# A change to a kernel

A Trainium2 kernel in raw Bass. Each change is traced through the code before it is run; then its result is given, and at the end why.

## The inputs

From the reference program:

~~~python
D_MODEL = 1024
BATCH = 1
SEQ = 256
DEPTH = 2
LRU_WIDTH = D_MODEL // 2
LRU_HEADS = 8
LRU_HEAD_DIM = LRU_WIDTH // LRU_HEADS
CONV_WIDTH = 4
LRU_C = 8.0
RWKV_WIDTH = D_MODEL // 2
RWKV_HEAD_DIM = 64
RWKV_HEADS = RWKV_WIDTH // RWKV_HEAD_DIM
DECAY_LORA = 64
AAA_LORA = 64
GATE_LORA = 128
RWKV_IN = 3 * RWKV_WIDTH + DECAY_LORA + AAA_LORA + GATE_LORA
EVEN_IN = 2 * LRU_WIDTH + RWKV_IN
GN_EPS = 64e-5
DIFF_HEAD_DIM = 64
DIFF_HEADS = D_MODEL // (2 * DIFF_HEAD_DIM)
DIFF_V_DIM = 2 * DIFF_HEAD_DIM
QKV_DIM = 2 * DIFF_HEADS * 2 * DIFF_HEAD_DIM + DIFF_HEADS * DIFF_V_DIM
ROPE_DIM = DIFF_HEAD_DIM // 4
ROPE_THETA = 500000.0
Q_BLOCK = 128
FFN_DIM = 2816
N_EXPERTS = 8
TOP_K = 2
EXPERT_DIM = 3584
RMS_EPS = 1e-6
F32 = jnp.float32
GRID_W = 64
CTX_LEN = 256
QBLK = 128
ROPE_THETA_2 = 10000.0
EPS = 1e-6
POOL_GROUPS = 4
POOL_CH = 64
POOL_DIM = POOL_GROUPS * POOL_CH
POOL_WINDOWS = (2, 4, 8, 16)
HEAD_DIM = 64
GQA_HEADS = 12
GQA_KV_HEADS = 4
MLA_HEADS = 8
MLA_V = 64
def setup_inputs(seed=0):
    out = dict(first_inputs(seed))
    for name, value in second_inputs(seed + 1).items():
        if name != "x":
            out[name + "_2"] = value
    return out
def setup_inputs(seed=0):
    import zlib
    import numpy as np
    out = dict(_drawn_inputs(seed))
    spreads = {}
    factors = {'e_gate_a_b': 8.0,
     'e_gate_x_b': 8.0,
     'e_k_k': 4.963,
     'e_k_a': 2.825,
     'e_gn_w': 3.714,
     'e_gn_b': 3.824,
     'o_k_norm': 3.162,
     'o_lambda_q1': 2.693,
     'o_subln': 3.998,
     'ctx_2': 3.295,
     'l0_ada_b_2': 4.057,
     'l0_norm_mix_2': 5.975,
     'l0_norm_ffn_2': 2.684,
     'l0_pool_scale_2': 5.824,
     'l0_q_gain_2': 8.0,
     'l0_k_gain_2': 8.0,
     'l1_ada_b_2': 4.533,
     'l1_norm_mix_2': 8.0,
     'l1_norm_ffn_2': 2.964,
     'l1_mla_q_a_gain_2': 8.0,
     'l1_mla_kv_a_gain_2': 8.0,
     'l1_mla_w_uq_2': 4.619,
     'l1_mla_q_gain_2': 8.0,
     'l1_mla_k_gain_2': 8.0,
     'l1_na_q_gain_2': 8.0,
     'l1_na_k_gain_2': 8.0,
     'l1_na_rpb_2': 40.765}
    for name, (base, spread) in spreads.items():
        noise = np.random.default_rng([zlib.crc32(name.encode()), seed]).standard_normal(out[name].shape)
        drawn = base * np.exp(spread * noise) if base else spread * noise
        out[name] = jnp.asarray(drawn.astype(out[name].dtype))
    for name, factor in factors.items():
        out[name] = (out[name] * factor).astype(out[name].dtype)
    return out
~~~

## The kernel

This version passes the check below. Parts that the changes do not touch are left out, as marked.

~~~python
import math
import numpy as np
import concourse.bass as bass
from concourse import mybir
from contextlib import ExitStack
P = 128
D = 1024
KD = D // P
T = 256
NT = T // P
F_FFN = 2816
N_EXP = 8
F_EXP = 3584
RING = 4
SLOT = 3 * D
# ... lines 16 to 48 left out
CAP = P
# ... lines 50 to 77 left out
def program(nc, x_in, ctx_in, pos_in, pack_in, const_in, band_in, bias_in, stream_in, out):
# ... lines 79 to 85 left out
    MUL, ADD, SUB, MAX, MIN = ALU.mult, ALU.add, ALU.subtract, ALU.max, ALU.min
    ctx = ExitStack()
    with ctx:
        def sb(name, cols, dt=f32):
            return ctx.enter_context(nc.sbuf_tensor(name, [P, cols], dt))
        with nc.sbuf_tensor("ring", [P, RING * SLOT], f32) as ring:
# ... lines 92 to 110 left out
        psum = ctx.enter_context(nc.psum_tensor("psum", [P, 8, 512], f32))
        sems = {}
        def sem(name):
            if name not in sems:
                sems[name] = ctx.enter_context(nc.semaphore(name))
            return sems[name]
# ... lines 117 to 128 left out
        def vec(name, i=0, n=1):
            o = PACK[name][0] + i
            return pack[:, o:o + n]
# ... lines 132 to 138 left out
        slot_of = [ring[:, r * SLOT:(r + 1) * SLOT] for r in range(RING)]
# ... lines 140 to 145 left out
        O_XN, O_HT, O_W = 0, 2048, 6144
# ... lines 147 to 149 left out
        def step(eng, ins, name):
            ins.then_inc(sem(name), 1)
            counts[name] = counts.get(name, 0) + 1
            eng.wait_ge(sem(name), counts[name])
# ... lines 154 to 179 left out
        def tokens_root_act(act, n):
            act.wait_ge(sem("x_squares"), squares[0])
            act.activation(inv_rms[:, 0:n], ss[:, 0:n], ACT.Sqrt, scale=1.0 / D, bias=eps_col).then_inc(sem("rms_out"), 1)
# ... lines 183 to 191 left out
        def norm_dve(dve, k, src, gain, shift, off, meanwhile=None, summed=False, xn=xn, rstd_ctx=None, bank=0, rooted=False, shared=False):
# ... lines 193 to 234 left out
        def first_low_dve(dve, gain, hi, lo):
            for half in range(2):
                dve.wait_ge(sem("x_hi"), half + 1)
                for c in range(4 * half, 4 * half + 4):
                    ins = dve.scalar_tensor_tensor(lo[:, c, :], chunk_ps(c), gain(c), hi[:, c, :].bitcast(f32), MUL, SUB)
                ins.then_inc(sem("x_lo"), 1)
            dve.sem_inc(sem("norm_half"), 1)
            dve.sem_inc(sem("norm_hT"), 1)
# ... lines 243 to 288 left out
        def idle_pe(pe, n, bank=7, cols=512):
            for _ in range(n):
                pe.matmul(psum[:, bank, 0:cols], ident, cst("mask4")[:, 0:cols], start=True, stop=True)
# ... lines 292 to 299 left out
        O_SPLIT = 11264
        w_hi, w_lo = [parts(O_SPLIT + i * 4 * D, 4 * D, "p (b n) -> p b n", b=2) for i in range(2)]
        d_hi, d_lo = [parts(O_SPLIT + (8 + 4 * i) * D, 4 * D, "p (b n) -> p b n", b=4)
                      for i in range(2)]
        x_hi, x_lo = [parts(o, 2048, "p (k t) -> p k t", k=KD) for o in (0, 27648)]
# ... lines 305 to 314 left out
        def gate_up_pe(pe, f, at, i, rest=None):
            r, turn, blk = at
            s, n, b = f["name"], f["n"], i % 2
            pe.wait_ge(sem(s + "_w_lo"), blk + 1)
            if i >= 2:
                pe.wait_ge(sem(s + "_h"), blk - 1)
            for part in range(2):
                for k in range(KD):
# ... lines 323 to 325 left out
                    if rest and part == 0 and k == KD // 2:
                        pe.wait_ge(sem("x_lo"), rest)
# ... lines 328 to 331 left out
        def down_pe(pe, f, at, i, first, last, marks=False):
            r, turn, blk = at
            s, b, tiles = f["name"], i % 2, f["n"] // P
            pe.wait_ge(sem(s + "_h"), blk + 1)
            pe.wait_ge(f["used"][r], turn + 1)
            for j in range(tiles):
                for hf in range(2):
                    dst = psum[:, f["bank"] - 2 * tiles + 2 * j + hf, :]
# ... lines 340 to 347 left out
        def blocks_pe(pe, f, ph, t0, b0, nb, spread, rest=None):
# ... lines 349 to 366 left out
        def split_act(act, f, at, i, first=0, end=3):
            r, turn, blk = at
            if first == 0:
                act.wait_ge(f["ready"][r], turn * 16 + 16)
# ... lines 371 to 375 left out
            if i >= 4 or f.get("ahead"):
                act.wait_ge(sem(f["name"] + "_dn"), blk - 3 + f.get("ahead", 0))
            act.activation(d_hi[:, i % 4, :], slot_of[r][:, 2 * D:3 * D], ACT.Copy).then_inc(sem(f["name"] + "_w_hi"), 1)
        def silu_act(act, f, at, i):
            r, turn, blk = at
            s, b = f["name"], i % 2
            act.wait_ge(sem(s + "_gu"), blk + 1)
            if i >= 2:
                act.wait_ge(sem(s + "_h"), blk - 1)
# ... lines 385 to 400 left out
        def split_dve(dve, f, at, i, first=0, end=3):
            r, turn, blk = at
            for part in range(first, end):
                o = part * D
                hi, lo = [w[:, (i + turn_by) % 2, o:o + D] if part < 2 else d[:, i % 4, :]
                          for w, d, turn_by in ((w_hi, d_hi, 0), (w_lo, d_lo, f["lo_turn"]))]
                dve.wait_ge(sem(f["name"] + "_w_hi"), blk * 3 + (part + 1))
                ins = dve.tensor_tensor(lo, slot_of[r][:, o:o + D], hi.bitcast(f32), SUB)
                if part == 1:
                    ins.then_inc(sem(f["name"] + "_w_lo"), 1)
                elif part == 2:
                    ins.then_inc(f["used"][r], 1)
        def hidden_dve(dve, f, at, i):
            r, turn, blk = at
            s, n, b = f["name"], f["n"], i % 2
            dve.wait_ge(sem(s + "_silu"), blk + 1)
# ... lines 417 to 419 left out
            dve.wait_ge(sem(s + "_h_hi"), blk + 1)
            dve.tensor_tensor(f["h_lo"][:, b, :], f["h"][:, b, :], f["h_hi"][:, b, :].bitcast(f32), SUB)\
               .then_inc(sem(s + "_h"), 1)
        def blocks_dve(dve, f, ph, t0, b0, nb, spread):
            def at(i, it=0):
                return place(ph, t0, b0, i, it)
            def stage(i, it=0):
                hidden_dve(dve, f, at(i, it), i)
                if i + 2 < nb:
                    split_dve(dve, f, at(i + 2, it), i + 2)
# ... lines 430 to 439 left out
        swiglu = blocks("ffn", T, 4, O_W, w_ready, w_used, x_hi, x_lo)
        def ffn_at(name, q, i):
            return place(FIRST[name] % RING, FIRST[name] // RING, q * NB_FFN, i, 0)
        def ffn_pe(pe, q, name, spread=None, f=swiglu, rest=None):
            n0 = FIRST[name]
            pe.wait_ge(sem("x_lo"), q + (2 if q else 1))
            blocks_pe(pe, f, n0 % RING, n0 // RING, q * NB_FFN, NB_FFN, spread, rest)
        def first_ffn_act(act, gain):
            own, nxt = ffn_at("e_ffn", 0, 0), ffn_at("e_ffn", 0, 1)
            act.activation(eps_root, eps_col, ACT.Sqrt)
            for j, cols in ((0, slice(0, 1)), (1, slice(1, 2 * NT))):
# ... lines 451 to 456 left out
                act.activation(inv_rms[:, cols], ss[:, cols], ACT.Sqrt, scale=1.0 / D, bias=eps_col)\
                   .then_inc(sem("rms_out"), 1)
                if j == 0:
                    split_act(act, swiglu, own, 0, 0, 1)
            split_act(act, swiglu, own, 0, 1, 2)
            rows_hi_act(act, 1, gain, x_hi, "x_hi")
            split_act(act, swiglu, own, 0, 2, 3)
# ... lines 464 to 470 stand in the diff
                if ready:
                    act.wait_ge(sem(("norm_half", "norm_hT")[half]), ready)
                act.activation(f["x_hi"][:, ks, :], hT[:, ks, T * cond:T * cond + T], ACT.Copy).then_inc(sem("x_hi"), 1)
        def ffn_x_lo_dve(dve, f, q, cond):
            for half in range(2):
                ks = slice(4 * half, 4 * half + 4)
                dve.wait_ge(sem("x_hi"), 2 * q + half + 1)
                ins = dve.tensor_tensor(f["x_lo"][:, ks, :], hT[:, ks, T * cond:T * cond + T],
                                        f["x_hi"][:, ks, :].bitcast(f32), SUB)
# ... lines 480 to 487 stand in the diff
                meanwhile()
            blocks_dve(dve, f, n0 % RING, n0 // RING, q * NB_FFN, NB_FFN, spread)
# ... lines 490 to 504 left out
        def out_tile_pe(pe, n0, lhs, j, first, last):
            for hfs in ((0,), (1,)) if last else ((0, 1),):
                for k in range(KD):
# ... lines 508 to 510 left out
                    w = slot_of[n % RING]
# ... lines 512 to 526 left out
        def split_out(name, lhs, hi, lo, xh, xl, piece0):
            whi, wlo = [parts(o, 7 * D, "p (k n) -> p k n", k=7) for o in (hi, lo)]
            x_hi, x_lo = [parts(o, 2048, "p (k t) -> p k t", k=KD) for o in (xh, xl)]
            return {"n0": FIRST[name], "lhs": lhs, "hi": whi, "lo": wlo, "xh": x_hi, "xl": x_lo, "piece0": piece0}
        def out_weights(f, k):
            return slot_of[(f["n0"] + k // 3) % RING][:, (k % 3) * D:(k % 3) * D + D]
# ... lines 533 to 621 left out
        def ada_act(act):
            act.wait_ge(sem("head_in"), 32)
            act.activation(scT, vec("cond", 0, 16), ACT.Silu).then_inc(sem("small_act"), 1)
# ... lines 625 to 649 left out
        def ada_rows_dve(dve):
            slot_used(dve, ada_slot(0, ADA_SLOTS - 1))
            dve.wait_ge(sem("ada_rows"), 1)
            step(dve, dve.tensor_tensor(ada_rows[0], ada_rows[0], psum[:, 6, 0:COLS], ADD), "ada_rows")
# ... lines 654 to 713 left out
        def e_x_dve(dve):
            for half in range(2):
                ks = slice(4 * half, 4 * half + 4)
# ... lines 717 to 727 left out
        def e_steps_dve(dve, i0, i1):
            for i in range(i0, i1):
                src, hi, lo = e_step(i)
                dve.wait_ge(sem("piece_hi"), 2 + i + 1)
                dve.tensor_tensor(lo, src, hi.bitcast(f32), SUB).then_inc(sem("piece_lo"), 1)
# ... lines 733 to 894 left out
        def lru_gelu_act(act):
            act.wait_ge(sem("pool_out"), 1)
            act.activation(gelu, gelu, ACT.Sigmoid, scale=2.0 * math.sqrt(2.0 / math.pi)).then_inc(sem("lru_act"), 1)
# ... lines 898 to 954 left out
        def rwkv_in_act(act):
# ... lines 956 to 976 left out
            act.activation(t4, t4, ACT.Exp, scale=-1.0).then_inc(sem("rw_act"), 1)
# ... lines 978 to 1295 left out
        def split_proj(tag, name, widths, tiles, n, hi, lo, x, piece0, done, turn=0, mm0=0):
# ... lines 1297 to 1313 left out
        def piece_dve(dve, f, i):
            src, hi, lo = piece(f, i)
            dve.wait_ge(sem("piece_hi"), f["piece0"] + i + 1)
            dve.tensor_tensor(lo, src, hi.bitcast(f32), SUB).then_inc(sem("piece_lo"), 1)
# ... lines 1318 to 1333 left out
                b, tiles = 4 * ((s + f["turn"]) % 2), f["tiles"][s]
# ... lines 1335 to 1490 left out
        def diff_act(act):
# ... lines 1492 to 1498 left out
            act.activation(dQT, psum[:, 0:4, :].rearrange("p b (c t) -> p (b c) t", c=2), ACT.Copy)\
               .then_inc(sem("q_fm"), 1)
            act.wait_ge(sem("heads_tr"), 2)
            act.activation(dKT[:, 4:8, :], psum[:, 6:8, :].rearrange("p b (c t) -> p (b c) t", c=2), ACT.Copy)\
               .then_inc(sem("q_fm"), 1)
            def exps(n):
# ... lines 1505 to 1508 left out
                for i in range(2):
                    ins = act.activation(dP[:, u, i, 0:w], psum[:, b + i, 0:w], ACT.Exp, bias=d_mx[:, b + i:b + i + 1],
                                         scale=0.125, accum_out=d_rs[:, b + i:b + i + 1])
# ... lines 1512 to 1541 left out
        def diff_pe(pe):
# ... lines 1543 to 1552 left out
            pe.wait_ge(sem("q_fm"), 2)
# ... lines 1554 to 1567 left out
            def turn(n):
# ... lines 1569 to 1613 left out
        xe = ar(6144, KD * CAP, "p (k s) -> p k s", k=KD)
# ... lines 1615 to 1622 left out
        before = tables[:, 0:P]
# ... lines 1624 to 1628 left out
        xe_hi, xe_lo = [parts(27648 + D * i, D, "p (k s) -> p k s", k=KD) for i in range(2)]
# ... lines 1630 to 1635 left out
        PAIRS = NB_EXP // 2
# ... lines 1637 to 1661 left out
        def moe_at(v, p):
            return 2 * (p % 2), v * G_EXP + p // 2, v * PAIRS + p
# ... lines 1664 to 1673 left out
        def moe_gather_pe(pe, v):
            pe.wait_ge(sem("moe_pick"), v + 1)
            for half in range(2):
# ... lines 1677 to 1679 left out
                ins.then_inc(sem("moe_gather"), 1)
        def moe_gate_up_pe(pe, at, first=False):
            r, turn, pair = at
            for k in range(KD):
                if first and k % 4 == 0:
                    pe.wait_ge(sem("moe_xe"), k // 4 + 1)
# ... lines 1686 to 1689 left out
                elif k == 4:
                    pe.wait_ge(e_used[r], turn + 1)
# ... lines 1692 to 1718 left out
        def moe_down_pe(pe, at, p):
            r, turn, pair = at
            pe.wait_ge(sem("moe_h"), pair + 1)
            pe.wait_ge(e_used[r + 1], turn + 1)
# ... lines 1723 to 1753 left out
            S(dve.tensor_tensor(router, router, vec("o_ln_ffn", 0, 8).unsqueeze(2).to_broadcast([P, KD, N_EXP]), MUL))
# ... lines 1755 to 1758 left out
        def route_act(act):
# ... lines 1760 to 1764 left out
            act.activation(inv_rms[:, 0:1], ss[:, 0:1], ACT.Sqrt, scale=1.0 / D, bias=eps_col).then_inc(sem("rms_out"), 1)
# ... lines 1766 to 1776 left out
            act.activation(inv_rms[:, 1:2], ss_rest, ACT.Sqrt, scale=1.0 / D, bias=root_bias).then_inc(sem("rms_out"), 1)
# ... lines 1778 to 1798 left out
        def route_dve(dve):
# ... lines 1800 to 1820 left out
            moe_split_lo(dve, moe_at(0, 0), 0, 0, 1)
            route_choice_dve(dve, 1)
            best = top.rearrange("p (j e) -> p e j", j=NT)
            S(dve.tensor_tensor(gts[:, 2:4], best[:, 1, :], best[:, 0, :], SUB))
# ... lines 1825 to 1830 left out
            S(dve.tensor_scalar(over, psum[:, 7, 16:24], float(CAP), None, ALU.is_gt))
# ... lines 1832 to 1840 left out
        def moe_pe(pe):
# ... lines 1842 to 1850 left out
            pe.matmul(psum[:, 7, 8:24].rearrange("p (a e) -> p a e", a=2), cst("ones"),
                      sel[:, :, 0].unsqueeze(1).to_broadcast([P, 2, N_EXP]), start=True, stop=False)
            route_logits_pe(pe, 1)
            first_sum(1, 1)
            idle_pe(pe, 1, 5, 256)
            pe.wait_ge(sem("moe_choice"), 2)
            pe.matmul(psum[:, 7, 8:16], before, sel[:, :, 1], start=False, stop=False)
            pe.matmul(psum[:, 7, 16:24], cst("ones"), sel[:, :, 1], start=False, stop=True).then_inc(sem("moe_routed"), 1)
# ... lines 1859 to 1864 stand in the diff
            moe_gate_up_pe(pe, moe_at(0, 1))
            pe.wait_ge(sem("moe_tables"), 1)
            def visit(v, more):
                for p in range(PAIRS):
                    if p > 0 and (p + 1 < PAIRS or more):
                        if p + 1 == PAIRS:
                            pe.wait_ge(sem("moe_xe"), v + 3)
                        moe_gate_up_pe(pe, moe_at(v, p + 1))
                    moe_down_pe(pe, moe_at(v, p), p)
# ... lines 1874 to 1879 left out
                    if p + 1 < PAIRS:
                        moe_transpose_pe(pe, moe_at(v, p + 1), p + 1, chunks_at(p + 1) if more else (),
                                         () if more else ctx_parts_at(p + 1), more)
                if more:
                    moe_transpose_pe(pe, moe_at(v, PAIRS), 0)
                    moe_gate_up_pe(pe, moe_at(v, PAIRS + 1))
# ... lines 1886 to 1895 left out
                                        stop=not more)
                    if not more:
                        ins.then_inc(sem("moe_sum"), 1)
# ... lines 1899 to 1908 stand in the diff
                src = piece_of(r, q)
                if q == 0:
                    act.wait_ge(e_ready[r], turn * 32 + 32)
                if q == 4:
                    act.wait_ge(e_ready[r + 1], turn * 32 + 32)
                if q < 4:
                    if free:
                        act.wait_ge(sem("moe_gu"), 4 * pair + (q - 3))
                    dst = steps_of(wp_hi[:, 0, :], 2 * q, 2)
                else:
                    act.wait_ge(sem("moe_dn"), 2 * pair + (q - 7 + AHEAD))
                    dst = d_hi[:, 2 * (p % 2) + q - 4, :]
                act.activation(dst, src, ACT.Copy).then_inc(sem("moe_w_hi"), 1)
        def moe_stage_act(act, at, nxt, p, chunks=(), ctx_parts=(), out=None, xe_next=False, between=None):
            if nxt is not None:
                moe_split_act(act, nxt, p + 1, 0, 3)
            act.wait_ge(sem("moe_gu"), 4 * at[2] + 4)
            act.activation(e_silu.rearrange("p (b n) -> p b n", b=2), gate_up[:, :, 0, :], ACT.Silu).then_inc(sem("moe_silu"), 1)
            if xe_next:
                act.activation(xe_hi, xe, ACT.Copy).then_inc(sem("moe_xe_hi"), 1)
            if nxt is not None:
                moe_split_act(act, nxt, p + 1, 3, 5)
            if out is not None:
                moe_out_act(act, out)
            if between:
                between()
            act.wait_ge(sem("moe_tr"), at[2] + 1)
            spare = [psum[:, 7, 2 * P:3 * P], psum[:, 7, 3 * P:4 * P]]
            for src, k in zip(spare, chunks):
                act.activation(xe[:, k, :], src, ACT.Copy, scale=vec("o_ln_ffn", k))
            for src, (c, j) in zip(spare, ctx_parts):
                act.activation(hT[:, c, T + j * P:T + j * P + P], src, ACT.Identity,
                               bias=mod[0][:, c, 1:2], scale=ge(0, 0, 1, c))
            act.activation(eh_hi, psum[:, 7, 0:2 * P].rearrange("p (b t) -> p b t", b=2), ACT.Copy)\
               .then_inc(sem("moe_h_hi"), 1)
            if nxt is not None:
                moe_split_act(act, nxt, p + 1, 5, 6)
        def moe_out_act(act, v):
            act.wait_ge(sem("moe_dn"), v * NB_EXP + (NB_EXP + AHEAD))
            for hf in range(2):
                act.activation(oute_hi[:, hf, :], psum[:, 4 + hf, :], ACT.Copy, scale=gate_s)\
                   .then_inc(sem("moe_out_act"), 1)
        def moe_act(act):
            route_act(act)
            moe_split_act(act, moe_at(0, 0), 0, 1, 3, False)
            act.wait_ge(sem("moe_choice"), 3)
            act.activation(gates[:, 0:2], gts[:, 2:4], ACT.Sigmoid, scale=-1.0)
            act.activation(gates[:, 2:4], gts[:, 2:4], ACT.Sigmoid).then_inc(sem("small_act"), 1)
            act.activation(junk[:, 0:2], cst("freq")[:, 0:2], ACT.Silu)
            n_more = moe_more(act)
# ... lines 1959 to 1965 stand in the diff
                    moe_stage_act(act, moe_at(v, p), moe_at(v, p + 1) if more or p + 1 < PAIRS else None, p,
                                  chunks_at(p) if more else (), () if more else ctx_parts_at(p),
                                  xe_next=more and p + 1 == PAIRS,
                                  between=(lambda: l0_piece_act(act, 0)) if not more and p + 1 == PAIRS else None)
                    if not more and p == CTX_AT + KD:
                        act.activation(l0_x[1][0], hT[:, :, T:2 * T], ACT.Copy).then_inc(sem("l0_x_hi"), 1)
                if more:
                    moe_stage_act(act, moe_at(v, PAIRS), moe_at(v, PAIRS + 1), 0, out=v)
# ... lines 1974 to 1978 left out
            visit(n_more, False)
        def moe_pool(pool):
# ... lines 1981 to 1986 stand in the diff
            n_more = moe_more(pool)
            pool.wait_ge(sem("moe_rows_in"), 16)
# ... lines 1989 to 2000 left out
        def moe_pick_dve(dve, v, j):
            at = visit_col(v, j)
# ... lines 2003 to 2018 stand in the diff
                src = piece_of(r, q)
                hi, lo = [steps_of(w[:, 0, :], 2 * q, 2) if q < 4 else d[:, 2 * (p % 2) + q - 4, :]
                          for w, d in ((wp_hi, d_hi), (wp_lo, d_lo))]
                eng.wait_ge(sem("moe_w_hi"), 6 * pair + (q + 1))
                ins = eng.tensor_tensor(lo, src, hi.bitcast(f32), SUB)
# ... lines 2024 to 2027 left out
        def moe_stage_dve(dve, at, nxt, p, out=None, xe_next=None, index=False):
            if nxt is not None:
# ... lines 2030 to 2036 stand in the diff
            if out is not None:
                moe_out_dve(dve, out)
# ... lines 2039 to 2049 left out
        def moe_out_dve(dve, v):
            for hf in range(2):
                dve.wait_ge(sem("moe_out_act"), 2 * v + (hf + 1))
                ins = dve.scalar_tensor_tensor(oute_lo[hf], psum[:, 4 + hf, :].rearrange("p (k t) -> p k t", k=2), gate_s,
                                               oute_hi[:, hf, :].bitcast(f32).rearrange("p (k t) -> p k t", k=2), MUL, SUB)
            ins.then_inc(sem("moe_out_dve"), 1)
        def moe_weights_pool(pool):
# ... lines 2057 to 2060 left out
            S(pool.tensor_tensor(gap, first, second, SUB))
# ... lines 2062 to 2067 left out
        def moe_more_visits_pool(pool):
# ... lines 2069 to 2073 left out
            S(pool.tensor_tensor(rank, rank, over, SUB))
# ... lines 2075 to 2084 left out
        def moe_more_values_pool(pool):
# ... lines 2086 to 2088 left out
            for dst, src in ((vsel, sel), (vpos, pos), (vwgt, wgt)):
                for n in range(extra):
                    own = which_tmp[:, 0:NT, :]
                    S(pool.tensor_tensor(own, which[:, n, :].unsqueeze(1).to_broadcast([P, NT, N_EXP]),
# ... lines 2093 to 2095 left out
                    S(pool.tensor_tensor(dst[:, 2 * (N_EXP + n):2 * (N_EXP + n) + NT], own[:, :, 0], own[:, :, 1], ADD))
            step(pool, pool.tensor_scalar(vpos[:, 2 * N_EXP:2 * MAX_VISITS], vpos[:, 2 * N_EXP:2 * MAX_VISITS], -float(CAP),
                                          None, ADD), "pool_out")
# ... lines 2099 to 2106 stand in the diff
            moe_split_lo(dve, nxt, 1, 0, 2)
            moe_hidden_dve(dve, own)
            moe_split_lo(dve, nxt, 1, 2, 4)
# ... lines 2110 to 2116 left out
        def moe_hidden_lo_dve(dve):
            dve.tensor_tensor(eh_lo, psum[:, 7, 0:2 * P].rearrange("p (b t) -> p b t", b=2), eh_hi.bitcast(f32), SUB)\
               .then_inc(sem("moe_h"), 1)
        def moe_dve(dve):
            route_dve(dve)
            moe_first_dve(dve)
            def visit(v, more, first=False):
                for p in range(1, PAIRS):
                    if not more and p + 1 == PAIRS:
                        l0_lo_dve(dve, 1, slice(0, KD), 1)
                    moe_stage_dve(dve, moe_at(v, p), moe_at(v, p + 1) if more or p + 1 < PAIRS else None, p,
                                  xe_next=v if more and p + 1 == PAIRS else None, index=more)
# ... lines 2129 to 2138 left out
                if more:
                    moe_stage_dve(dve, moe_at(v, PAIRS), moe_at(v, PAIRS + 1), 0, out=v)
# ... lines 2141 to 2159 left out
        def spread_out_dve(dve, q, dst, bank=6):
            dve.wait_ge(sem("spread_ps"), q + 1)
            step(dve, dve.tensor_copy(dst, psum[:, bank:bank + 2, :].rearrange("p b n -> p (b n)")), "spread_ev")
        def spread_dve(dve, q, layer, idx, cond, dst, diag, bank=6):
            spread_diag_dve(dve, layer, idx, cond, diag)
            spread_out_dve(dve, q, dst, bank)
        def spread_pe(pe, q, diag, bank=6):
            pe.wait_ge(sem("spread_diag"), q + 1)
            for b in range(2):
                ins = pe.matmul(psum[:, bank + b, :], cst("ones"), diag[:, 512 * b:512 * b + 512], start=True, stop=True)
            ins.then_inc(sem("spread_ps"), 1)
        at_mx, at_rs, at_rc = sm("at_mx", 4), sm("at_rs", 4), sm("at_rc", 4)
# ... lines 2172 to 2178 stand in the diff
                un, b = units[n], 2 * (n % 2)
                if n >= 2:
                    pe.wait_ge(sem("at_exp"), u0 + n - 1)
                for i in range(2):
                    ins = pe.matmul(psum[:, b + i, 0:un["keys"]], un["q"][i], un["k"][i], start=True, stop=True)
                ins.then_inc(sem("at_s"), 1)
            def turn(n):
                b = n % 2
                if u0 + n >= 2:
                    pe.wait_ge(sem("at_o"), u0 + n - 1)
                for i in range(2):
                    pe.wait_ge(sem("at_norm"), 2 * (u0 + n) + i + 1)
                    for c in range(units[n]["keys"] // P):
                        ins = pe.transpose(psum[:, 4 + 2 * b + i, c * P:(c + 1) * P], probs[:, b, i, c * P:(c + 1) * P],
                                           ident)
                ins.then_inc(sem("at_t"), 1)
            def values(n):
                un, b = units[n], n % 2
                nb = un["keys"] // P
                pe.wait_ge(sem("at_tev"), u0 + n + 1)
                for c in range(nb):
                    for i in range(2):
                        rows = un["rows"][i]
                        ins = pe.matmul(psum[rows:rows + 64, 4 + 2 * b, 0:P], un["v"][i][c], pT[:, b, i, c, :],
                                        start=(c == 0), stop=(c == nb - 1))
                ins.then_inc(sem("at_pv"), 1)
            for s in attn_slots(len(units)):
                if s < len(units):
# ... lines 2207 to 2212 stand in the diff
                    values(s - 3)
        def attn_act(act, units, probs, pT, scale, between={}):
            u0 = at_n["act"]
            at_n["act"] += len(units)
            def exps(n):
                b, keys = n % 2, units[n]["keys"]
# ... lines 2219 to 2221 left out
                for i in range(2):
                    ins = act.activation(probs[:, b, i, 0:keys], psum[:, 2 * b + i, 0:keys], ACT.Exp,
                                         bias=at_mx[:, 2 * b + i:2 * b + i + 1], scale=scale,
                                         accum_out=at_rs[:, 2 * b + i:2 * b + i + 1])
                ins.then_inc(sem("at_exp"), 1)
            def turned(n):
                b, keys = n % 2, units[n]["keys"]
# ... lines 2229 to 2231 left out
                act.activation(pT[:, b, :, 0:keys // P, :],
                               psum[:, 4 + 2 * b:6 + 2 * b, 0:keys].rearrange("p i (c q) -> p i c q", q=P),
                               ACT.Copy).then_inc(sem("at_tev"), 1)
            def out(n):
                act.wait_ge(sem("at_pv"), u0 + n + 1)
                for rows, dst in units[n]["o"]:
                    ins = act.activation(dst, psum[rows, 4 + 2 * (n % 2), 0:P], ACT.Copy)
                ins.then_inc(sem("at_o"), 1)
            for s in attn_slots(len(units)):
                if s < len(units):
                    exps(s)
                if s in between:
                    between[s]()
                if 0 <= s - 1 < len(units):
                    turned(s - 1)
                if 0 <= s - 2 < len(units):
                    out(s - 2)
        def attn_dve(dve, units, probs, scale, ready=None, between={}):
            u0 = at_n["dve"]
            at_n["dve"] += len(units)
            def S(ins, name="dve_step"):
                step(dve, ins, name)
            def maxima(n):
# ... lines 2255 to 2258 left out
                if units[n]["bias"] is not None:
                    S(dve.tensor_tensor(psum[:, b:b + 2, 0:T], psum[:, b:b + 2, 0:T], units[n]["bias"], ADD))
                S(dve.tensor_reduce(at_mx[:, b:b + 2], psum[:, b:b + 2, 0:units[n]["keys"]], AX.X, MAX))
# ... lines 2262 to 2280 left out
        g_probs = ar(20480, 2048, "p (u i k) -> p u i k", u=2, i=2)
        g_pT = ar(22528, 2048, "p (u i b q) -> p u i b q", u=2, i=2, b=4)
# ... lines 2283 to 2311 left out
        def l0_piece_dve(dve, i):
            src, hi, lo = l0_piece(i)
            dve.wait_ge(sem("piece_hi"), L0_PIECE0 + i + 1)
            dve.tensor_tensor(lo, src, hi.bitcast(f32), SUB).then_inc(sem("piece_lo"), 1)
        def l0_lo_dve(dve, cond, ks, turn):
            dve.wait_ge(sem("l0_x_hi"), turn)
# ... lines 2318 to 2322 left out
        def l0_units():
            out = []
            for j in range(4):
                keys = 4 * P if j < 2 else 2 * P
                k0 = 4 * P - keys
                for p in (1, 2, 3, 4, 5, 0):
                    hs = HEADS0[2 * p:2 * p + 2]
                    kv = [h // 3 for h in hs]
                    rows = [64 * (h % 2) for h in hs]
                    out.append({"keys": keys, "bias": None,
                                "q": [gQT[64 * i:64 * i + 64, p, j * P:(j + 1) * P] for i in range(2)],
                                "k": [gKT[64 * i:64 * i + 64, kv[i] // 2, k0:4 * P] for i in range(2)],
                                "v": [[g_in[:, b, 1280 + 64 * kv[i]:1344 + 64 * kv[i]] for b in range(k0 // P, 4)]
                                      for i in range(2)],
                                "rows": rows,
                                "o": [(slice(r, r + 64), mixT[2 + h // 2][r:r + 64, j * P:(j + 1) * P])
                                      for r, h in zip(rows, hs)]})
            return out
# ... lines 2341 to 2393 left out
        def l0_pe(pe):
# ... lines 2395 to 2405 left out
            pe.wait_ge(sem("q_fm"), 3)
# ... lines 2407 to 2413 left out
            def pooled():
                for m in range(2):
                    for c in range(2):
                        ins = pe.matmul(psum[:, 6 + m, c * T:c * T + T], mat("pool_w")[:, c * P:(c + 1) * P],
                                        dT[:, m, c, :], start=True, stop=True)
                ins.then_inc(sem("pool_y"), 1)
# ... lines 2420 to 2426 stand in the diff
                if k < G_PLAIN:
                    return pe.matmul(dst, mixT[k][:, j * P:(j + 1) * P], g_weights(slot_of, k)[:, cols],
                                     start=(k == 0), stop=False)
# ... lines 2430 to 2434 left out
            def rows(ks, j, hf):
                for k in ks:
# ... lines 2437 to 2460 left out
            for n, ks in enumerate((range(0, 3), range(3, 6), range(6, 8))):
                rows(ks, 1, 1).then_inc(w_used[(n_out + n) % RING], 1)
# ... lines 2463 to 2484 left out
        def g_split_dve(dve, k0, k1):
            for k in range(k0, k1):
                dve.wait_ge(sem("piece_hi"), G_PIECE0 + k - G_PLAIN + 1)
                dve.tensor_tensor(g_weights(r_slot, k), g_weights(slot_of, k), g_hi(k).bitcast(f32), SUB)
                dve.tensor_tensor(g_mix(k).rearrange("p (m n) -> p m n", m=2), mixT[k].rearrange("p (m n) -> p m n", m=2),
                                  g_xh(k).bitcast(f32), SUB).then_inc(sem("piece_lo"), 1)
        def l0_act(act):
# ... lines 2492 to 2521 left out
            act.activation(gQT[:, 1:6, :], psum[:, 1:6, :], ACT.Copy).then_inc(sem("q_fm"), 1)
# ... lines 2523 to 2525 left out
            act.activation(gQT[:, 0, :], psum[:, 5, :], ACT.Copy).then_inc(sem("q_fm"), 1)
            def pooled_out():
                act.wait_ge(sem("pool_y"), 1)
                for c in range(2):
                    ins = act.activation(mixT[c][:, 0:T], psum[:, 6, c * T:c * T + T], ACT.Copy,
                                         scale=vec("l0_pool_scale_2", c))
                ins.then_inc(sem("q_fm"), 1)
# ... lines 2533 to 2553 left out
        def l0_dve(dve):
# ... lines 2555 to 2572 left out
            def pooled_out():
# ... lines 2574 to 2634 left out
        def last_ffn_act(act):
# ... lines 2636 to 2640 left out
            def values(j, cs):
                for c in cs:
                    ins = act.activation(last_hv[:, c, TOKENS[j]], last_ps(j, c), ACT.Identity, bias=last_shift(c),
                                         scale=last_gain(c))
                step(act, ins, "act_step")
            def high(j, ks):
                act.activation(x_hi[:, ks, TOKENS[j]], last_hv[:, ks, TOKENS[j]], ACT.Copy).then_inc(sem("x_hi"), 1)
# ... lines 2648 to 2651 left out
            act.activation(inv_rms[:, 0:1], ss[:, 0:1], ACT.Sqrt, scale=1.0 / D, bias=eps_col).then_inc(sem("rms_out"), 1)
# ... lines 2653 to 2661 left out
            act.activation(inv_rms[:, 1:2], ss_rest, ACT.Sqrt, scale=1.0 / D, bias=root_bias).then_inc(sem("rms_out"), 1)
# ... lines 2663 to 2677 left out
        def last_ffn_dve(dve, scale_row, tmp):
# ... lines 2679 to 2687 left out
            def low(j, ks, n):
                dve.wait_ge(sem("x_hi"), n)
# ... lines 2690 to 2709 left out
            low(1, slice(2, 4), 10).then_inc(sem("x_lo"), 1)
# ... lines 2711 to 2713 left out
            low(1, slice(4, 8), 11).then_inc(sem("x_lo"), 1)
# ... lines 2715 to 2737 left out
        def pair_pe(pe):
            pe.wait_ge(sem("x_lo"), 3)
            for i in range(N_PAIR):
                half = i // NB_FFN
                if i == NB_FFN:
                    pe.wait_ge(sem("x_lo"), 4)
                gate_up_pe(pe, pair[half], pair_at(i), i)
                turn = turn_at(i)
# ... lines 2746 to 2763 left out
        def pair_act(act):
# ... lines 2765 to 2771 left out
            for i in range(N_PAIR):
# ... lines 2773 to 2777 left out
                turn = turn_at(i)
                if turn:
                    n, c = turn
                    act.wait_ge(sem("pair_tr"), KD * n + c + 1)
                    dst, gain, shift = ((ctx_fm[:, c, :], ge(1, 0, 1, c), mod[1][:, c, 1:2]) if n else
# ... lines 2783 to 2788 left out
                if i == CTX_TURN + KD:
                    act.wait_ge(sem("pair_ev"), 2 * KD)
                    act.activation(x_hi, ctx_fm, ACT.Copy).then_inc(sem("px_hi"), 1)
# ... lines 2792 to 2805 left out
        def pair_dve(dve):
            for i in range(N_PAIR):
# ... lines 2808 to 2823 left out
                if i == CTX_TURN + KD:
                    dve.wait_ge(sem("px_hi"), 5)
                    dve.tensor_tensor(x_lo, ctx_fm, x_hi.bitcast(f32), SUB).then_inc(sem("px_lo"), 1)
# ... lines 2827 to 2888 left out
        def l1_piece_dve(dve, i):
            src, hi, lo = l1_piece(i)
            dve.wait_ge(sem("piece_hi"), L1_PIECE0 + i + 1)
            dve.tensor_tensor(lo, src, hi.bitcast(f32), SUB).then_inc(sem("piece_lo"), 1)
# ... lines 2893 to 2981 left out
        def l1_pe(pe):
# ... lines 2983 to 3059 left out
            attn_pe(pe, l1_units(), m_probs, m_pT, between={0: na_keys, 1: lambda: pe.wait_ge(sem("l1_act"), L1_FM + 4)})
            pe.wait_ge(sem("at_o"), at_n["pe"])
            out_split_pe(pe, l1_split, lambda: spread_pe(pe, 4, l1_diag))
        def l1_act(act):
# ... lines 3064 to 3113 left out
            act.activation(mqT[0:96], psum[0:96, 0:4, :].rearrange("p b (h t) -> p (b h) t", h=2), ACT.Copy,
                           scale=96.0 ** -0.5).then_inc(sem("l1_act"), 1)
# ... lines 3116 to 3134 left out
        def l1_dve(dve):
# ... lines 3136 to 3158 left out
            for half in range(2):
                ks = slice(4 * half, 4 * half + 4)
# ... lines 3161 to 3208 left out
        def _(sp):
# ... lines 3210 to 3212 left out
            for r in range(2):
                sp.dma_start(slot_of[r], stream_in[r]).then_inc(w_ready[r], 16)
            for dst, src, n, end in ((const, const_in, N_HEAD, N_CONST), (pack, pack_in, N_VEC, N_PACK)):
                sp.dma_start(dst[:, n:end], src[:, n:end]).then_inc(sem("pack_in"), 16)
            for r in range(2, RING):
                sp.dma_start(slot_of[r], stream_in[r]).then_inc(w_ready[r], 16)
            sp.dma_start(pos_i[:, :], pos_in).then_inc(sem("ctx_in"), 16)
            g_end = N_SLOTS_PADDED // RING
            with sp.Fori(1, min(G_MOE, g_end)) as g:
                for r in range(RING):
                    sp.wait_ge(w_used[r], g)
                    sp.dma_start(slot_of[r], stream_in[g * RING + r]).then_inc(w_ready[r], 16)
# ... lines 3225 to 3251 left out
            for r in range(RING):
                sp.wait_ge(e_used[r], n_visits * G_EXP)
                sp.dma_start(slot_of[r], stream_in[G_MOE * RING + r]).then_inc(w_ready[r], 16)
            n0 = FIRST["l1_in"]
            g0 = n0 // RING + 1
            with sp.Fori(G_MOE + 1, g0) as g:
                for r in range(RING):
                    sp.wait_ge(w_used[r], g)
                    sp.dma_start(slot_of[r], stream_in[g * RING + r]).then_inc(w_ready[r], 16)
            for n in [*range(g0 * RING, n0 + 4), n0 + 6, n0 + 7, n0 + 4, n0 + 5, *range(n0 + 8, (g0 + 2) * RING)]:
                sp.wait_ge(w_used[n % RING], n // RING)
                sp.dma_start(slot_of[n % RING], stream_in[n]).then_inc(w_ready[n % RING], 16)
            with sp.Fori(g0 + 2, g_end) as g:
                for r in range(RING):
                    sp.wait_ge(w_used[r], g)
                    sp.dma_start(slot_of[r], stream_in[g * RING + r]).then_inc(w_ready[r], 16)
# ... lines 3268 to 3304 left out
        def _(act):
# ... lines 3306 to 3310 left out
            act.activation(lexp, lz, ACT.Exp, scale=-1.0).then_inc(sem("lru_act"), 1)
# ... lines 3312 to 3338 left out
            first_ffn_act(act, lambda c: vec("e_ln_ffn", c))
# ... lines 3340 to 3346 left out
        def _(dve):
            dve.wait_ge(sem("x_in"), 16)
            norm_dve(dve, 0, x_tm, lambda c: vec("e_ln_mix", c), None, 0, lambda: dve.wait_ge(sem("head_in"), 32))
# ... lines 3350 to 3358 left out
            rwkv_keys_dve(dve)
            rwkv_in_dve(dve)
            rwkv_dve(dve)
# ... lines 3362 to 3371 stand in the diff
                add_tile_tokens_dve(dve, 0, x_tm, j)
                dve.sem_inc(sem("route_x"), 1)
            raw_lo_dve(dve, lambda c: vec("o_ln_mix", c), x_hi, x_lo)
# ... lines 3375 to 3514 left out
~~~

## The check

Each version is built for the chip and then run in the instruction-level simulator with its race detector on. The run must end, and the outputs must be finite and agree with the reference within bounds. A version can fail by a data race, a semaphore race, a deadlock, NaN or inf, wrong values, a read of memory that it has not written, or a refusal by the build. The simulator fills memory that was never written with NaN and refuses most reads of bytes that still belong to an earlier tile. The race detector takes semaphore waits and drains, with what follows from them, as order. Queue order serves between TensorE's matmuls and transposes, except in the row-tile case below; on another engine it does not order a compute instruction's write after an earlier compute instruction's read, whatever the distance. It also counts as data races, when nothing orders them, two engines on one PSUM bank and 32-partition quadrant, reads included; two matmuls from different row tiles of one tiling mode into one bank and quadrant; and two Pool instructions in which different Q7 cores both read or both write the same 16 partitions, the cores being counted from each operand's start partition. A wait on an engine's compute instruction covers its earlier compute instructions. Most reads of SBUF or PSUM bytes last written under another tensor's name are refused, padding included.

## Change 1, to the kernel above

~~~diff
--- before.py
+++ after.py
@@ -464,7 +464,10 @@
             split_act(act, swiglu, nxt, 1)
             blocks_act(act, swiglu, FIRST["e_ffn"] % RING, FIRST["e_ffn"] // RING, 0, NB_FFN)
         def first_weights_pool(pool):
-            split_dve(pool, swiglu, ffn_at("e_ffn", 0, 0), 0, 1, 2)
+            r, turn, blk = ffn_at("e_ffn", 0, 0)
+            pool.wait_ge(sem("ffn_w_hi"), 1)
+            pool.tensor_tensor(w_lo[:, 0, 0:D], slot_of[r][:, 0:D], w_hi[:, 0, 0:D].bitcast(f32), SUB)\
+                .then_inc(sem("first_low"), 1)
         def ffn_x_hi_act(act, f, cond, ready=None):
             for half in range(2):
                 ks = slice(4 * half, 4 * half + 4)
@@ -480,8 +483,6 @@
             ins.then_inc(sem("x_lo"), 1)
         def ffn_dve(dve, q, name, spread=None, meanwhile=None, f=swiglu):
             n0 = FIRST[name]
-            if q == 0:
-                dve.wait_ge(sem("ffn_w_lo"), 1)
             split_dve(dve, f, ffn_at(name, q, 0), 0, 2, 3)
             split_dve(dve, f, ffn_at(name, q, 1), 1)
             if meanwhile:
@@ -1859,6 +1860,7 @@
             idle_pe(pe, 1, 6)
             pe.wait_ge(sem("norm_xn"), 5)
             moe_gather_pe(pe, 0)
+            idle_pe(pe, 1, 6)
             n_more = moe_more(pe)
             moe_gate_up_pe(pe, moe_at(0, 0), True)
             moe_transpose_pe(pe, moe_at(0, 0), 0)
@@ -1899,10 +1901,15 @@
             with pe.Fori(0, n_more) as v:
                 visit(v, True)
             visit(n_more, False)
+        def picked(k):
+            return psum[:, 4 + k // 4, (k % 4) * CAP:(k % 4) * CAP + CAP]
         def moe_xe_act(act, half):
-            ks = slice(4 * half, 4 * half + 4)
-            act.wait_ge(sem("moe_xe_own"), half + 1)
-            act.activation(xe_hi[:, ks, :], xe[:, ks, :], ACT.Copy).then_inc(sem("moe_xe_hi"), 1)
+            act.wait_ge(sem("moe_gather"), half + 1)
+            for c in range(4):
+                k = 4 * half + c
+                ins = act.activation(xe_hi[:, k, :], picked(k), ACT.Copy, scale=vec("o_ln_ffn", k))
+                if c % 2:
+                    ins.then_inc(sem("moe_xe_hi"), 1)
         def moe_split_act(act, at, p, first=0, end=6, free=True):
             r, turn, pair = at
             for q in range(first, end):
@@ -1959,7 +1966,7 @@
             moe_split_act(act, moe_at(0, 0), 0, 3, 4, False)
             for half in range(2):
                 moe_xe_act(act, half)
-                moe_split_act(act, moe_at(0, 0), 0, 4 + half, 5 + half, False)
+            moe_split_act(act, moe_at(0, 0), 0, 4, 6, False)
             moe_stage_act(act, moe_at(0, 0), moe_at(0, 1), 0)
             def visit(v, more):
                 for p in range(1, PAIRS):
@@ -1981,6 +1988,7 @@
             pool.wait_ge(sem("norm_xn"), 5)
             pool.dma_start(x_rows.rearrange("(j p) d -> p j d", p=P), x_tm).then_inc(sem("moe_rows_in"), 16)
             moe_weights_pool(pool)
+            pool.wait_ge(sem("moe_xe"), 2)
             moe_split_lo(pool, moe_at(0, 0), 0, 4, 6)
             moe_more_visits_pool(pool)
             moe_more_values_pool(pool)
@@ -2003,16 +2011,13 @@
             ins = dve.tensor_scalar(pick[:, j, :], cst("iota"), vpos[:, at], vsel[:, at], ALU.is_equal, MUL)
             if j + 1 == NT:
                 ins.then_inc(sem("moe_pick"), 1)
-        def moe_xe_rows_dve(dve, half):
-            ks = slice(4 * half, 4 * half + 4)
-            dve.wait_ge(sem("moe_gather"), half + 1)
-            gain = vec("o_ln_ffn", 4 * half, 4).unsqueeze(2).to_broadcast([P, 4, CAP])
-            step(dve, dve.tensor_tensor(xe[:, ks, :], psum[:, 4 + half, :].rearrange("p (c s) -> p c s", c=4), gain, MUL),
-                 "moe_xe_own")
         def moe_xe_lo_dve(dve, half):
-            ks = slice(4 * half, 4 * half + 4)
-            dve.wait_ge(sem("moe_xe_hi"), half + 1)
-            dve.tensor_tensor(xe_lo[:, ks, :], xe[:, ks, :], xe_hi[:, ks, :].bitcast(f32), SUB).then_inc(sem("moe_xe"), 1)
+            for c in range(4):
+                k = 4 * half + c
+                if c % 2 == 0:
+                    dve.wait_ge(sem("moe_xe_hi"), k // 2 + 1)
+                ins = dve.scalar_tensor_tensor(xe_lo[:, k, :], picked(k), vec("o_ln_ffn", k), xe_hi[:, k, :].bitcast(f32), MUL, SUB)
+            ins.then_inc(sem("moe_xe"), 1)
         def moe_split_lo(eng, at, p, first=0, end=6):
             r, turn, pair = at
             for q in range(first, end):
@@ -2030,7 +2035,7 @@
                 moe_split_lo(dve, nxt, p + 1, 0, 3)
             moe_hidden_dve(dve, at)
             if xe_next is not None:
-                dve.wait_ge(sem("moe_xe_hi"), xe_next + 3)
+                dve.wait_ge(sem("moe_xe_hi"), xe_next + 5)
                 dve.tensor_tensor(xe_lo, xe, xe_hi.bitcast(f32), SUB).then_inc(sem("moe_xe"), 1)
             if nxt is not None:
                 moe_split_lo(dve, nxt, p + 1, 3, 5)
@@ -2099,8 +2104,6 @@
         def moe_first_dve(dve):
             own, nxt = moe_at(0, 0), moe_at(0, 1)
             moe_split_lo(dve, own, 0, 1, 3)
-            moe_xe_rows_dve(dve, 0)
-            moe_xe_rows_dve(dve, 1)
             moe_xe_lo_dve(dve, 0)
             moe_split_lo(dve, own, 0, 3, 4)
             moe_xe_lo_dve(dve, 1)
@@ -2172,7 +2175,7 @@
         at_n = {"pe": 0, "act": 0, "dve": 0}
         def attn_slots(n):
             return range(n + 3)
-        def attn_pe(pe, units, probs, pT, between={}):
+        def attn_pe(pe, units, probs, pT, between={}, rest=0):
             u0 = at_n["pe"]
             at_n["pe"] += len(units)
             def scores(n):
@@ -2207,6 +2210,8 @@
                     scores(s)
                 if s in between:
                     between[s]()
+                if rest and s - 1 == len(units):
+                    idle_pe(pe, rest, 2 * ((len(units) - 2) % 2))
                 if 0 <= s - 2 < len(units):
                     turn(s - 2)
                 if 0 <= s - 3 < len(units):
@@ -2420,7 +2425,7 @@
             def pooled_out():
                 pe.wait_ge(sem("q_fm"), 5)
                 pe.wait_ge(sem("pool_yev"), 1)
-            attn_pe(pe, l0_units(), g_probs, g_pT, between={1: pooled, 2: lambda: pe.wait_ge(sem("q_fm"), 4), 3: pooled_out})
+            attn_pe(pe, l0_units(), g_probs, g_pT, between={1: pooled, 2: lambda: pe.wait_ge(sem("q_fm"), 4), 3: pooled_out}, rest=1)
             pe.wait_ge(sem("at_o"), at_n["pe"])
             def part(k, j, hf):
                 dst, cols = psum[:, 2 * j + hf, :], slice(hf * 512, hf * 512 + 512)
@@ -3362,10 +3367,11 @@
             rwkv_out_dve(dve)
             first_row_dve(dve, 0, slice(0, 1))
             first_row_dve(dve, 1, slice(1, 2 * NT))
+            ada_rows_dve(dve)
+            dve.wait_ge(sem("first_low"), 1)
+            split_dve(dve, swiglu, ffn_at("e_ffn", 0, 0), 0, 1, 2)
+            first_low_dve(dve, lambda c: vec("e_ln_ffn", c), x_hi, x_lo)
             step(dve, dve.tensor_copy(ctx_rstd, inv_rms[:, NT:2 * NT]), "dve_step")
-            ada_rows_dve(dve)
-            split_dve(dve, swiglu, ffn_at("e_ffn", 0, 0), 0, 0, 1)
-            first_low_dve(dve, lambda c: vec("e_ln_ffn", c), x_hi, x_lo)
             ffn_dve(dve, 0, "e_ffn", None, lambda: ada_mods_dve(dve, 0))
             first_pieces_dve(dve, qkv_split, 0, 1)
             for j in range(NT):
~~~

### Trace

1. The hunks in order.
- `first_weights_pool`: Pool now writes `w_lo[:, 0, 0:D]` (part 0) after `ffn_w_hi >= 1` and increments the new `first_low`. It no longer does part 1.
- `ffn_dve`: the wait `ffn_w_lo >= 1` for q = 0 is removed.
- `moe_pe`: `idle_pe(pe, 1, 6)` is added after `moe_gather_pe`, writing bank 6.
- `picked(k)`, `moe_xe_act`: ACT reads PSUM banks 4 and 5 directly into `xe_hi` after `moe_gather`, with two `moe_xe_hi` increments per half.
- `moe_act`: both halves run first, then `moe_split_act` 4..6.
- `moe_pool`: new wait `moe_xe >= 2`.
- `moe_xe_rows_dve` is removed, with `moe_xe_own` and the first write of `xe`. `moe_xe_lo_dve` reads `picked(k)` from PSUM.
- `moe_stage_dve`: the `moe_xe_hi` threshold goes from +3 to +5.
- `attn_pe`: argument `rest` adds an idle matmul into a score bank; `l0_pe` passes `rest=1`.
- DVE main: reordered, waits on `first_low`, does part 1, and copies `ctx_rstd` later.

2. First FFN split. `blk = 0`, `i = 0`. Pool waits `ffn_w_hi >= 1`, which is ACT's part 0 from `split_act(act, swiglu, own, 0, 0, 1)`. DVE waits `first_low >= 1`, then `ffn_w_hi >= 2`, writes part 1 and increments `ffn_w_lo` to 1. PE's `pe.wait_ge(sem(s + "_w_lo"), blk + 1)` therefore follows both parts. All `ffn_w_lo` increments now come from DVE, so the removed wait guarded a mix of incrementers that no longer exists. The slot release `f["used"][r]` at part 2 comes after the `first_low` wait, so Pool's read of the slot precedes the refill. The index `(i + lo_turn) % 2` against the literal 0 depends on `blocks`, whose lines are left out.

3. `moe_xe_hi` counts. ACT increments at c = 1 and c = 3 of each half: values 1, 2 (k = 1, 3) and 3, 4 (k = 5, 7). The first `xe_next` copy makes 5, and `xe_next + 5` with v = 0 is 5. The count agrees with the old form (two increments, +3).

4. PSUM reads of `picked(k)`. The bank is `4 + k // 4` and the columns are `(k % 4) * 128` onward, on all 128 partitions. So k = 0..3 lie in bank 4 and k = 4..7 in bank 5.
- ACT, half 0: reads k = 0, then k = 1 (`moe_xe_hi` = 1), then k = 2, then k = 3 (`moe_xe_hi` = 2). All four reads are in bank 4, with no wait between them.
- DVE, half 0, c = 0: `dve.wait_ge(sem("moe_xe_hi"), k // 2 + 1)` is a wait for 1. It then reads `picked(0)` and `picked(1)`, both in bank 4.

Are DVE's reads of k = 0, 1 ordered against ACT's reads of k = 2, 3? The value 1 covers only ACT's k = 0 and k = 1. ACT's k = 2 and k = 3 have only `act.wait_ge(sem("moe_gather"), half + 1)` before them, and that comes from PE.

DVE's preceding work is `moe_split_lo(dve, own, 0, 1, 3)`, which waits `moe_w_hi >= 2` and `>= 3`. ACT produces those in `moe_split_act(..., 1, 3, False)`, before `moe_xe_act`, so they do not cover k = 2, 3. In the other direction, ACT waits on nothing that DVE increments after those reads.

The two engines thus read bank 4, in the same four quadrants, with no order either way. The Trainium skill, "PSUM — Partial Sum Buffer", states that ScalarE and VectorE reading one bank and quadrant collide even on disjoint columns. The check counts this as a data race, reads included.

5. Half 1. DVE first runs `moe_split_lo(dve, own, 0, 3, 4)`, waiting `moe_w_hi >= 4`, which ACT gives before `moe_xe_act`. At c = 0, k = 4, it waits `moe_xe_hi >= 3`, covering ACT's k = 4, 5 only. ACT's k = 6, 7 in bank 5 are unordered against DVE's k = 4, 5 in bank 5. The fault of step 4 repeats. The c = 2 reads wait for 2 and 4, which cover the whole half, so those are ordered.

6. Operand legality. `scalar_tensor_tensor(xe_lo, picked(k), vec(...), xe_hi.bitcast(f32), MUL, SUB)` has one PSUM tensor input, an SBUF pointer scalar and one SBUF input, all starting at partition 0. The Trainium skill, "PSUM — Partial Sum Buffer", allows VectorE one tensor input from PSUM. Shapes are [128, 128] throughout. The ACT copy takes a [128, 1] scale. No build refusal follows from these lines.

7. Reads of `xe`. With its first write removed, `xe` is next read at `act.activation(xe_hi, xe, ACT.Copy)` under `xe_next`, where `more` holds. It is written earlier in that visit by `act.activation(xe[:, k, :], src, ...)` for `chunks_at(p)`. The definition of `chunks_at` is left out, so coverage of all eight chunks is not traced.

8. Release of banks 4 and 5. `moe_xe` still gets one increment per half from DVE, after waits for `moe_xe_hi` 2 and 4, so it covers ACT's reads too. PE waits `moe_xe >= 1` and `>= 2` in `moe_gate_up_pe(..., True)` at k = 0 and k = 4. The banks that gate-up writes are left out.

9. Pool's wait `moe_xe >= 2`. DVE reaches it through `moe_w_hi >= 4` and `moe_xe_hi >= 4`, both from ACT. The printed ACT lines up to there wait on `moe_choice`, `e_ready` and `moe_gather`; `moe_more` is left out. No printed line makes these depend on Pool's later `moe_split_lo(pool, ..., 4, 6)`, so no cycle appears.

10. Idle matmuls. The MoE one writes bank 6 right after the gather; other users of bank 6 at that point are in lines left out. In `attn_pe`, `len(units)` = 4 × 6 = 24, and the idle matmul runs at s = 25 into bank `2 * (22 % 2)` = 0. Bank 0 last held the scores of unit 22. At s = 24, `turn(22)` waits `at_norm >= 2 * (u0 + 22) + 2`. The DVE lines that increment `at_norm` are left out, so its link to `exps(22)` is not shown, and this step stays open.

11. The later `ctx_rstd` copy reads `inv_rms[:, 2:4]` after `first_low_dve` increments `norm_half` and `norm_hT`. The next writer of those columns is not printed.

12. Weighing. Steps 4 and 5 show, from printed lines alone, two engines on one PSUM bank and quadrant with no semaphore order, on every schedule. Steps 2, 10 and 11 leave only possible faults in unseen lines, and the counts of step 3 agree. The forecast is a data race, first on bank 4, between DVE's read of `picked(0)` and ACT's read of `picked(2)`.

Verdict before the run: it fails with a data race (chance of passing: 4 in 100).

### Result

The version failed with a data race.

~~~text
PsumBankConflict: PSUM bank conflict (core 0): DVE READ(psum) and the earlier Activation READ(psum) both use PSUM bank 4, partitions 0-31, and nothing orders them: the earlier instruction is Activation instruction #424 and engine DVE is only synchronized with Activation instructions through #422.
Prior Instruction I-12134 : ACT Activation out=[dt.float32r@r_high_set+17792:[[19456, 128], [1, 128]]] in=[dt.float32@psum_set+2432:[[4096, 128], [1, 128]], 0, dt.float32@pack_set+27:[[3585, 128], [1, 1]], 0] func=ActivationFunctionType.Copy  update:S[moe_xe_hi]++1
Current Instruction I-15855 : DVE TensorScalarPtr wait:S[moe_xe_hi]>=1 out=[dt.float32r@r_high_set+18432:[[19456, 128], [1, 128]]] in=[dt.float32@psum_set+2048:[[4096, 128], [1, 128]], dt.float32@pack_set+24:[[3585, 128], [1, 1]], dt.float32@r_high_set+17408:[[19456, 128], [1, 128]]] op0=AluOpType.mult reverse0=False op1=AluOpType.subtract reverse1=False apply_transpose=False is_tensor_scalar_addr=False is_scalar_tensor_tensor=True is_tensor_tensor_scan=False negate_second_output=False 
~~~

## Trying a fix

Step 4 found this: the DVE read at psum_set+2048 is `picked(0)`, waiting only for `moe_xe_hi` 1, while Activation #424, at +2432, is `picked(3)`, past #422. Step 5's half 1 repeats it. DVE must wait for each half's last increment, 2 and 4.

~~~diff
--- before.py
+++ after.py
@@ -2015,6 +2015,6 @@
             for c in range(4):
                 k = 4 * half + c
-                if c % 2 == 0:
-                    dve.wait_ge(sem("moe_xe_hi"), k // 2 + 1)
+                if c == 0:
+                    dve.wait_ge(sem("moe_xe_hi"), 2 * half + 2)
                 ins = dve.scalar_tensor_tensor(xe_lo[:, k, :], picked(k), vec("o_ln_ffn", k), xe_hi[:, k, :].bitcast(f32), MUL, SUB)
             ins.then_inc(sem("moe_xe"), 1)
~~~

The waits for 2 and 4 put all four ACT reads of bank 4, then of bank 5, before DVE's reads of that bank. ACT still makes four increments, so `xe_next + 5` holds. ACT needs nothing from DVE in between, so no cycle appears. What remains is a fault that the collision hid: the idle matmuls, the literal `w_lo` index and the later `ctx_rstd` copy rest on left-out lines. A pass is likely. Chance of passing: 86 in 100.

The patched version passed the check.

The run confirms that DVE's waits for 2 and 4 close both collisions. It was not run on a chip, and it tests no hunk of the change alone. The patch cures the fault: DVE's first two reads of each half no longer overlap ACT's last two copies, while the direct PSUM reads stay. The forecast's remaining doubts, as it says, rested on left-out lines. No other printed place needed mending for this check.

## Why change 1 failed

The rule comes from the check and agrees with the Trainium skill, "PSUM — Partial Sum Buffer": order is owed per bank and quadrant, not per column. That page says a chip raises `PSUM_COLLISION` and colliding readers mostly get wrong data, so a chip is exposed whenever the two streams overlap. Before the change only DVE read these banks at this point; ACT read `xe` in SBUF.

The trace in hindsight. The forecast of a data race on bank 4 was right, and steps 4 and 5 decided it. Step 12 named ACT's read of `picked(2)`; the message names `picked(3)`, which step 4 also listed as unordered. The message does not report the bank 5 fault of step 5; the patched version's wait for 4 removes it.

Steps 2, 7, 8, 9, 10 and 11 rested on left-out lines (`blocks`, `chunks_at`, the gate-up banks, `moe_more`, `at_norm`, the next writer of `inv_rms`). The patch touches none of the lines they trace except DVE's waits before `moe_xe`, and the patched version passes, which settles these doubts for the check only.

To carry over. When a change makes two engines use one PSUM bank and hands over chunk by chunk, map each chunk to its bank and check that every access by one engine, reads included, is ordered before or after every access by the other to that bank and quadrant, not just to the columns it needs.
